# A change to a kernel

A Trainium2 kernel in Tile. Each change is traced through the code before it is run; then its result is given, and at the end why.

## The inputs

From the reference program:

~~~python
D_MODEL = 1024
BATCH = 1
SEQ = 2048
DEPTH = 1
DEC_BATCH = 8
DEC_SEQ = 16
PAST_LEN = 1024
CHUNK = 64
MIX_WIDTH = D_MODEL
RET_WIDTH = MIX_WIDTH // 2
RET_HEADS = 4
RET_HEAD_DIM = RET_WIDTH // RET_HEADS
SSM_WIDTH = MIX_WIDTH - RET_WIDTH
SSM_GROUP = 16
SSM_GROUPS = SSM_WIDTH // SSM_GROUP
SSM_STATE = 64
IN_WIDTH = 4 * RET_WIDTH + 2 * SSM_WIDTH
ROPE_BASE = 10000.0
EPS = 1e-6
DT_MIN = 1e-3
DT_MAX = 1e-1
LAMBDA_RE_MAX = -1e-4
kernel_name = "retnet_s5_parallel_heads_stream_step"
_first_inputs = setup_inputs
_narrow_inputs = setup_inputs
~~~

The reference program's inputs, by name, type and shape:

~~~text
x_prompt: float32 [1, 2048, 1024]
x_sample: float32 [8, 16, 1024]
state_ret: float32 [1, 8, 4, 128, 128]
state_ssm_re: float32 [1, 8, 32, 64]
state_ssm_im: float32 [1, 8, 32, 64]
norm_g: float32 [1, 1024]
w_in: float32 [1, 1024, 3072]
ret_norm_g: float32 [1, 4, 128]
ssm_lambda_re: float32 [1, 32, 64]
ssm_lambda_im: float32 [1, 32, 64]
ssm_log_step: float32 [1, 32]
ssm_b_re: float32 [1, 32, 64, 16]
ssm_b_im: float32 [1, 32, 64, 16]
ssm_c_re: float32 [1, 32, 16, 64]
ssm_c_im: float32 [1, 32, 16, 64]
ssm_d: float32 [1, 512]
w_glu: float32 [1, 512, 512]
b_glu: float32 [1, 512]
w_out: float32 [1, 1024, 1024]
final_norm_g: float32 [1024]
~~~

## The kernel

This version passes the check below. Parts that the changes do not touch are left out, as marked.

~~~python
import math
from contextlib import ExitStack
import numpy as np
import concourse.bass as bass
import concourse.tile as tile
from concourse import mybir
from concourse._compat import with_exitstack
# ... lines 8 to 13 stand in the diff
PSUM = bass.MemoryType.PSUM
DRAM = bass.MemoryType.DRAM
D = 1024
NK = 8
NH = 4
# ... lines 19 to 24 stand in the diff
    m, l = np.arange(128)[:, None], np.arange(128)[None, :]
    c[:, 0:128] = m <= l
    c[:, 128:256] = (m <= l) & (m // 16 == l // 16)
    t = np.arange(128)
    i = t % 16
    even = (t // 16) % 2 == 0
    for h in range(NH):
        sc = 128.0 ** -0.5
        c[:, 256 + h] = GAM[h] ** (127 - t) * sc
        c[:, 260 + h] = GAM[h] ** (15 - i) * sc
        c[:, 264 + h] = GAM[h] ** (15 - i) * sc * even
# ... lines 36 to 43 left out
    half = 64
    inv = (10000.0 ** (-np.arange(half) / half)).astype(np.float32)
    pos = np.concatenate([np.arange(2048), np.tile(1024 + np.arange(16), 8)]).astype(np.float32)
    ang = (pos[:, None] * inv[None, :]).astype(np.float32).astype(np.float64)
    rot = np.concatenate([np.cos(ang), np.sin(ang)], axis=1)
    return np.eye(128, dtype=np.float32), c.astype(np.float32), rot.astype(np.float32)
@with_exitstack
def kernel_body(ctx: ExitStack, tc: tile.TileContext, eye, cst, rot, x_prompt, x_sample, state_ret,
# ... lines 52 to 55 left out
    dma = nc.sync.dma_start
    act = nc.scalar.activation
    V = nc.vector
    G = nc.gpsimd
    mm = nc.tensor.matmul
    tr = nc.tensor.transpose
    def dap(t, off, ap):
        return bass.AP(tensor=t.tensor, offset=t.offset + off, ap=ap)
    def pool(name, bufs=1, st=ctx, **kw):
        return st.enter_context(tc.tile_pool(name=name, bufs=bufs, **kw))
    def right(name, st):
        return pool(name, st=st, side="right", reuse_waits="tile")
# ... lines 68 to 75 stand in the diff
    ud = dr.tile([512, 8, NCOL], F32, name="ud")
    gd = dr.tile([512, 8, NCOL], F32, name="gd")
    yd = dr.tile([512, 8, 280], F32, name="yd")
    od = dr.tile([17, 128, NH, 128], F32, name="od")
    td = dr.tile([32, 128, 128], F32, name="td")
    wd = dr.tile([16, 128, 4, 128], F32, name="wd")
# ... lines 82 to 101 stand in the diff
    def orow(t):
        src = y_prompt if t < 16 else y_sample
        return dap(src, (t * 128 * D) if t < 16 else 0, [[D, 128], [1, D]])
    def rsqrt_col(out, ss, eb, tmp):
# ... lines 106 to 124 stand in the diff
            p = pbank(bank, "hnps")
# ... lines 126 to 141 stand in the diff
            dma(o, self.src)
# ... lines 143 to 168 stand in the diff
        def __init__(self):
            self.off, self.named = 0, {}
        def __call__(self, name, shape, bufs=1, share=None):
            if name not in self.named:
                n = int(np.prod(shape[1:]))
                if share is None:
# ... lines 175 to 181 left out
            o = q[0] + (q[3] % q[2]) * q[1]
            q[3] += 1
            v = zf[:shape[0], o:o + q[1]]
            if len(shape) > 2:
# ... lines 186 to 223 stand in the diff
    def warm_up(n):
        for _ in range(n):
            mm(pw[:, 0:128], warm, warm, start=True, stop=True)
    warm_up(13)
    def idle(n):
        for _ in range(n):
            yield 1
    def s5_setup():
        n16 = [128, 16]
        L3 = sa("L3", [16, 3, 128])
# ... lines 234 to 242 left out
        for r, src in ((0, b_re), (1, b_im)):
            dma(Bm[:, r], dap(src, 0, [[16, 128], [2048, 16], [1, 16]]))
        for r, src in ((0, c_re), (1, c_im)):
# ... lines 246 to 252 left out
        pt = pbank("sc", "lamps")
# ... lines 254 to 265 left out
        pt = pbank("o", "hps")
# ... lines 267 to 271 left out
        pt = pbank("sc", "cps")
# ... lines 273 to 277 left out
        WS = sa("WS", [128, 6, 192], share="ws")
        def exp_(out, x, n):
            M = 12582912.0 + 127.0
            t0, t1, t2, t3 = (WS[:, i, 0:n] for i in range(4))
# ... lines 282 to 300 left out
        TH = sa("TH", [128, 12, 16])
# ... lines 302 to 310 left out
        CS = sa("CS", [128, 2, 12, 16])
        M0 = 12582912.0
        th = TH.rearrange("p a b -> p (a b)")
        cs, sn = (CS[:, i].rearrange("p a b -> p (a b)") for i in range(2))
        t0, t1, t2, t3, kf, m = (WS[:, i, :] for i in range(6))
        cq, sq = kf, m
# ... lines 317 to 332 left out
        V.scalar_tensor_tensor(t1, t1, 1.0, th, op0=OP.add, op1=OP.mult)
# ... lines 334 to 348 left out
        t0, t1, t2 = z(), z(), z()
# ... lines 350 to 403 left out
        for b4 in range(8):
# ... lines 405 to 408 left out
            for q in range(2):
                g = g0 + q
                cb = [Ct[:, r, g, None, :].to_broadcast([128, 9, 16]) for r in range(2)]
# ... lines 412 to 449 left out
            src = ka[:, 112:240]
# ... lines 451 to 461 left out
        for E, nmax, i0 in ((EB, 32, 3), (EA, 8, 8)):
# ... lines 463 to 465 left out
            while n <= nmax:
# ... lines 467 to 469 left out
                if 1 < n < nmax:
                    sh = [128, 16, n - 1]
                    ub = [CS[:, r, i, :, None].to_broadcast(sh) for r in range(2)]
                    yield from cmul(E[:, :, 0, n + 1:2 * n], E[:, :, 1, n + 1:2 * n], E[:, :, 0, 1:n], E[:, :, 1, 1:n], ub[0], ub[1], sh)
# ... lines 474 to 476 left out
    p = pbank("st", "smps")
    tr(p[:, 0:8], smalls[0:8, 0, :], ident[:8, :8])
    tr(p[:, 8:12], smalls[0:4, 1, :], ident[:4, :4])
    tr(p[:, 12:16], smalls[0:4, 2, :], ident[:4, :4])
    DT = sa("DT", [64, 8])
# ... lines 482 to 498 stand in the diff
    pend_store = []
# ... lines 500 to 507 stand in the diff
        if ci == 0 and not gate:
            nm = ("ct", "tw", "wt", "ws")[cb]
            off = sa.named[nm][0]
# ... lines 511 to 545 stand in the diff
            mm(self.pj, hl, w[:, 0, :], start=False, stop=k == NK - 1)
# ... lines 547 to 571 stand in the diff
                tr(p[:, q * 128:(q + 1) * 128], self.rot[:, q].rearrange("p a d -> p (a d)"), ident)
            self.qkT = tp.tile([128, 2, 128], F32, name="qkT", bufs=2)
            act(self.qkT, p[:, 0:256].rearrange("p (q n) -> p q n", q=2), AF.Copy)
        def r2(self):
            p = pbank("sc", "scps")
            mm(p[:, 0:128], self.qkT[:, 1, :], self.qkT[:, 0, :], start=True, stop=True)
            self.sm = tp.tile([128, 128], F32, tag="sm", name="sm", bufs=1)
# ... lines 579 to 581 left out
        def stats(self, o):
            h_ = self.h
            s = tp.tile([128, 4], F32, name="ss", bufs=2)
# ... lines 585 to 589 left out
        def r3(self):
            h_, t = self.h, self.t
# ... lines 592 to 606 left out
        def r3s_load(self):
            self.Sb = tp.tile([128, 8, 128], F32, tag="Sb", name="Sb", bufs=1)
            dma(self.Sb, dap(state_ret, self.h * 16384, [[128, 128], [65536, 8], [1, 128]]))
        def r3s(self):
            h_ = self.h
            Sb = self.Sb
# ... lines 613 to 619 left out
        def state(self, q):
            Sb = self.Sb
# ... lines 622 to 634 left out
        def r4(self):
            p = pbank("tr", "onps")
            tr(p[:, 0:128], self.on, ident)
            onT = tp.tile([128, 128], F32, name="onT", bufs=2)
            act(onT, p[:, 0:128], AF.Copy, scale=rgT[:, self.h:self.h + 1])
            self.onT = onT
        def st(self):
            dma(dap(od, self.t * 65536 + self.h * 128, [[512, 128], [1, 128]]), self.onT)
    stream, hooks = [], {}
# ... lines 644 to 704 stand in the diff
        hook(n + 13, s.r1)
        hook(n + 15, s.r2)
        if s.t < 16:
            hook(n + 21, s.r3)
            hook(n + 26, s.r4)
            hook(n + 30, s.st)
        else:
            hook(n, s.r3s_load)
            hook(n + 17, s.r3s)
            hook(n + 23, s.r3s2)
            for q in range(4):
# ... lines 716 to 729 stand in the diff
        hook(i, hns[t].stat)
# ... lines 731 to 749 stand in the diff
    class S5:
        def __init__(self, g):
            self.g = g
        def load_v(self):
            g = self.g
            x = xp.tile([128, D], F32, tag="x", name="uraw", bufs=2)
            self.ur = x[:, 0:2 * NCOL].rearrange("p (e n) -> p e n", e=2)
            self.vr = x[:, 2 * NCOL:2 * NCOL + 256].rearrange("p (e n) -> p e n", e=2)
            dma(self.vr, dap(wd, g * 65536, [[512, 128], [128, 2], [1, 128]]))
            for e in range(2):
                dma(self.ur[:, e, :], dap(ud, (2 * g + e) * 16 * 8 * NCOL, [[NCOL, 8], [8 * NCOL, 16], [1, NCOL]]))
        def load_y(self):
# ... lines 762 to 767 left out
        def split_u(self, l):
            if l == 0:
                self.U = s5("U5", [128, 2, 2, NCOL], F32R, 2)
                act(self.U[:, 0], self.ur, AF.Copy)
            else:
                V.tensor_tensor(self.U[:, 1], self.ur, self.U[:, 0].bitcast(F32), OP.subtract)
        def split_v(self, l):
            if l == 0:
                self.wv = s5("wv", [128, 2, 2, 128], F32R)
                act(self.wv[:, 0], self.vr, AF.Copy)
            else:
                V.tensor_tensor(self.wv[:, 1], self.vr, self.wv[:, 0].bitcast(F32), OP.subtract)
        def split_c(self, l):
            if l == 0:
                self.wc = s5("wc", [128, 2, 4, 128], F32R)
                act(self.wc[:, 0], self.cr, AF.Copy)
            else:
                V.tensor_tensor(self.wc[:, 1], self.cr, self.wc[:, 0].bitcast(F32), OP.subtract)
        def split_h(self, l):
            H, g = self.H, self.g
            if l == 0:
                self.hl = s5("hl", [128, 2, 2, NCOL], F32R)
                act(self.hl[:, 0], H, AF.Copy)
                G.tensor_copy(finp[:, :, g:g + 1], H[:, :, 256:257])
                for e in range(2):
                    G.tensor_copy(fins[:, e, :, g:g + 1], H[:, e, 259:281:3, None])
            else:
                V.tensor_tensor(self.hl[:, 1], H, self.hl[:, 0].bitcast(F32), OP.subtract)
        def tables(self, i):
# ... lines 797 to 800 left out
            E = self.E
# ... lines 802 to 805 left out
            ev = [E[:, r, 0:256].rearrange("p (a b) -> p a b", a=8) for r in range(2)]
# ... lines 807 to 832 left out
        def rot1(self, i):
            E = self.E
            if i == 0:
                self.t4 = [s5(f"q{j}", [128, NCOL]) for j in range(4)]
            v, e = ((0, 0), (1, 1), (1, 0), (0, 1))[i]
            V.tensor_tensor(self.t4[i][:, 1:], self.Vs[:, v, :], E[:, e, 1:], OP.mult)
        def rot2(self, i):
            t4 = self.t4
            if i == 0:
                self.Dv = s5("dh", [128, 2, NCOL])
                V.memset(self.Dv[:, :, 0:1], 0.0)
            Dv = self.Dv
            G.tensor_tensor(Dv[:, i, 1:], t4[2 * i][:, 1:], t4[2 * i + 1][:, 1:], OP.subtract if i else OP.add)
            G.tensor_copy(Dv[:, i, 257:280:3], h0[:, i, self.g::16])
        def scan(self, i):
            if i == 0:
                self.Gs = s5("Vs", [128, 2, NCOL])
            V.tensor_tensor_scan(self.Gs[:, i, :], self.Rm, self.Dv[:, i, :], 0.0, OP.mult, OP.add)
        def unrot(self, i):
            E, Gs = self.E, self.Gs
            if i == 0:
                self.t4 = [s5(f"q{j}", [128, NCOL]) for j in range(4)]
            t4 = self.t4
            V.tensor_tensor(t4[2 * i], Gs[:, 0, :], E[:, i, :], OP.mult)
            G.tensor_tensor(t4[2 * i + 1], Gs[:, 1, :], E[:, 1 - i, :], OP.mult)
        def states(self, i):
            t4 = self.t4
            if i == 0:
                self.H = s5("dh", [128, 2, NCOL])
            e, r = i // 2, i % 2
            q = slice(e * 64, (e + 1) * 64)
            V.tensor_tensor(self.H[r * 64:r * 64 + 64, e, :], t4[2 * r][q], t4[2 * r + 1][q], OP.add if r else OP.subtract)
# ... lines 865 to 873 left out
            self.ys = ubp.tile([128, 560], F32, tag="ub", name="ysb", bufs=2).rearrange("p (e n) -> p e n", e=2)
            for e in range(2):
                act(self.ys[:, e, :], self.py[e][:, 0:280], AF.Copy)
        def gelu1(self):
            self.gw = s5("gw", [128, 2, 280])
            act(self.gw, self.ys, AF.Square, scale=0.044715 ** 0.5)
        def gelu2(self):
            V.scalar_tensor_tensor(self.gw, self.gw, 1.0, self.ys, op0=OP.add, op1=OP.mult)
        def gelu3(self):
            act(self.gw, self.gw, AF.Tanh, scale=0.7978845608028654)
        def gelu4(self):
            V.scalar_tensor_tensor(self.ys, self.gw, 1.0, self.ys, op0=OP.add, op1=OP.mult)
        def store(self):
            for e in range(2):
# ... lines 888 to 966 stand in the diff
        def loadz(self):
            t = self.t
# ... lines 969 to 1000 stand in the diff
            G.tensor_tensor(z, th, self.g[:, cb, :], OP.mult)
# ... lines 1002 to 1033 stand in the diff
                    sh = dict(t=8)
                    mv = m[:, 4 + cb, :, :].rearrange("p l (j t) -> p l j t", t=8)
                    act(mv[:, 0], z, AF.Copy)
                    V.tensor_tensor(mv[:, 1], z, mv[:, 0].bitcast(F32), OP.subtract)
                else:
                    mv = m[:, 4 + cb, :, :].rearrange("p l (b h t) -> p l b h t", h=2, t=8)
                    for hf in range(2):
                        z = zbuf[0][:, cb, :, 257 + hf:257 + hf + 22:3].rearrange("p t b -> p b t")
# ... lines 1042 to 1048 stand in the diff
            for k in range(NK):
                w = wo[hf][k].t
                mm(p, m[:, k, 0, :], w[:, 0, cw], start=k == 0, stop=False)
                mm(p, m[:, k, 0, :], w[:, 1, cw], start=False, stop=False)
                mm(p, m[:, k, 1, :], w[:, 0, cw], start=False, stop=k == NK - 1)
            if lo == 0:
                self.s = zp.tile([128, 8], F32, name="fs", bufs=2)
                self.r = zp.tile([128, D], F32, name="res", bufs=2)
            V.tensor_tensor(self.x[:, c], p, self.x[:, c], OP.add)
            act(self.r[:, c], self.x[:, c], AF.Square, scale=1.0 / 32.0, accum_out=self.s[:, i:i + 1])
# ... lines 1059 to 1064 left out
        def last(self):
# ... lines 1066 to 1078 left out
            act(self.r[:, 0:512], x[:, 0:512], AF.Copy, scale=s[:, 5:6])
            nc.scalar.dma_start(dap(y_sample, 0, [[D, 128], [1, 512]]), self.r[:, 0:512])
        def store(self):
            dma(orow(self.t), self.r)
    outs = [Out(t) for t in range(17)]
    hook(G0 + 44, outs[0].load)
    hook(G0 + 46, outs[1].load)
    hook(G0 + 58, outs[0].split_o)
    dma(C, cst)
    for t in range(8):
        for k in range(NK):
            def slot(t=t, k=k):
# ... lines 1091 to 1117 stand in the diff
        if t + 1 < 17:
            outs[t + 1].split()
        if t == 16:
            outs[15].store()
            outs[16].last()
# ... lines 1123 to 1125 left out
        if t > 0:
            outs[t - 1].store()
# ... lines 1128 to 1136 left out
def kernel(**inputs):
# ... lines 1138 to 1143 left out
    eye, cst, rot = host_constants()
    arrays, args = {}, []
    for name, a in [("eye", eye), ("cst", cst), ("rot", rot)] + [(n, inputs[n]) for n in _INS]:
        a = _np.ascontiguousarray(a)
        arrays[f"in_{name}_dram"] = a
        args.append(nc.dram_tensor(f"in_{name}_dram", a.shape, _mybir.dt.from_np(a.dtype), kind="ExternalInput").ap())
    for i, shape in enumerate(_OUTS):
        args.append(nc.dram_tensor(f"out_{i}_dram", shape, _mybir.dt.float32, kind="ExternalOutput").ap())
# ... lines 1152 to 1155 left out
~~~

## The check

Each version is built for the chip and then run in the instruction-level simulator with its race detector on. The run must end, and the outputs must be finite and agree with the reference within bounds. A version can fail by a data race, a semaphore race, a deadlock, NaN or inf, wrong values, a read of memory that it has not written, or a refusal by the build. The simulator fills memory that was never written with NaN and refuses most reads of bytes that still belong to an earlier tile. Tile gives a tile its slot at its first write; tiles of one tag take their slots in the order in which the code first writes them, while other ready work may be reordered; a deadlock over slots is found when the kernel is built.

## Change 1, to the kernel above

~~~diff
--- before.py
+++ after.py
@@ -8,6 +8,7 @@
 F32 = mybir.dt.float32
 F32R = mybir.dt.float32r
 BF16 = mybir.dt.bfloat16
+F16 = mybir.dt.float16
 I32 = mybir.dt.int32
 AF = mybir.ActivationFunctionType
 OP = mybir.AluOpType
@@ -19,6 +20,7 @@
 EPS = 1e-6
 NCOL = 281
 CW = 128 * 2 + 24 + NCOL + 16
+HS = 1024.0
 GAM = [1.0 - 2.0 ** (-5.0 - h) for h in range(NH)]
 def host_constants():
     c = np.zeros((128, CW), np.float64)
@@ -68,8 +70,6 @@
     dr = pool("dr", space=DRAM)
     ps = pool("ps", space=PSUM)
     per = pool("per")
-    stM = ctx.enter_context(ExitStack())
-    mid = right("mid", stM)
     ctx.enter_context(tc.manual_schedule())
     def pbank(tag, name):
         return ps.tile([128, 512], F32, tag=tag, name=name, bufs=2 if tag in ("pj", "aux") else 1)
@@ -82,20 +82,20 @@
     C = per.tile([128, CW], F32, name="C")
     ident = per.tile([128, 128], F32, name="ident")
     cmask, smask = C[:, 0:128], C[:, 128:256]
-    vsp, vss, vse, vso = (C[:, 256 + 4 * i:260 + 4 * i] for i in range(4))
     ebp, ebs = C[:, 272:276], C[:, 276:280]
     scanm = C[:, 280:280 + NCOL]
     diag16 = C[:64, 280 + NCOL:]
-    half_ = per.tile([128, 2], F32, name="half_")
+    half_ = per.tile([128, 3], F32, name="half_")
     epsc = half_[:, 0:1]
     nhalf = half_[:, 1:2]
+    epsh = half_[:, 2:3]
     V.memset(epsc, EPS)
     V.memset(nhalf, -0.5)
-    R1 = per.tile([128, 9, NK, 2, 128], F32R, name="R1")
-    rots = mid.tile([128, 9, 128], F32, name="rots")
+    V.memset(epsh, EPS / HS ** 2)
     gcol = per.tile([128, 20], F32, name="gcol")
+    ones = per.tile([128, 128], F32, name="ones")
+    V.memset(ones, 1.0)
     ngT, rgT, bgT, fdT = gcol[:, 0:8], gcol[:, 8:12], gcol[:, 12:16], gcol[:, 16:20]
-    EB = mid.tile([128, 16, 2, 32], F32, name="EB")
     def xrow(t):
         src = x_prompt if t < 16 else x_sample
         return dap(src, (t * 128 * D) if t < 16 else 0, [[D, 128], [1, D]])
@@ -106,19 +106,17 @@
         G.tensor_tensor(tmp, ss, eb, OP.add)
         G.tensor_tensor(out, tmp, nhalf, OP.pow)
     class Hn:
-        def __init__(self, t, slot, pl):
-            self.t, self.slot, self.pl = t, slot, pl
+        def __init__(self, t):
+            self.t = t
         def load(self, buf=None):
-            self.x = self.pl.tile([128, D], F32, tag="x", name="xt", bufs=2) if buf is None else buf()
+            self.x = xp.tile([128, D], F32, tag="x", name="xt", bufs=2) if buf is None else buf()
             dma(self.x, xrow(self.t))
-        def angles(self):
-            dma(rots[:, self.slot, :], dap(rot, self.t * 128 * 128, [[128, 128], [1, 128]]))
         def stat(self):
-            s = self.pl.tile([128, 4], F32, tag="xs", name="xs", bufs=3)
+            s = xp.tile([128, 4], F32, tag="xs", name="xs", bufs=3)
             self.s = s
-            j = R1[:, self.slot, 0:4, :, :].rearrange("p k l n -> p (k l n)")
-            act(j, self.x, AF.Square, scale=1.0 / 32.0, accum_out=s[:, 0:1])
-            rsqrt_col(s[:, 2:3], s[:, 0:1], epsc, s[:, 1:2])
+            j = R1[:, self.t, 0:4, :, :].rearrange("p k l n -> p (k l n)")
+            act(j, self.x, AF.Square, scale=1.0 / (32.0 * HS), accum_out=s[:, 0:1])
+            rsqrt_col(s[:, 2:3], s[:, 0:1], epsh, s[:, 1:2])
         def norm(self):
             V.tensor_scalar(self.x, self.x, self.s[:, 2:3], None, OP.mult)
         def half(self, q, bank="aux"):
@@ -126,16 +124,22 @@
             for j in range(4):
                 k = 4 * q + j
                 tr(p[:, j * 128:(j + 1) * 128], self.x[:, k * 128:(k + 1) * 128], ident)
-            hh = R1[:, self.slot, 4 * q:4 * q + 4, 0, :]
+            hh = R1[:, self.t, 4 * q:4 * q + 4, 0, :]
             pv = p.rearrange("p (k n) -> p k n", k=4)
             act(hh, pv, AF.Copy)
-            V.tensor_tensor(R1[:, self.slot, 4 * q:4 * q + 4, 1, :], pv, hh.bitcast(F32), OP.subtract)
+            V.tensor_tensor(R1[:, self.t, 4 * q:4 * q + 4, 1, :], pv, hh, OP.subtract)
     wr = pool("wr", bufs=3)
+    nraw = [0]
+    def rawtile():
+        nraw[0] += 1
+        i = (nraw[0] - 1) % 8
+        pl = wr if i < 3 or wr2[0] is None else wr2[0]
+        return pl.tile([128, 512], F32, tag="raw", name="raw")
     class Ws:
-        def __init__(self, src, dst, scale=None):
-            self.src, self.dst, self.scale = src, dst, scale
-        def load(self, raw=None):
-            self.raw = wr.tile([128, 512], F32, tag="raw", name="raw") if raw is None else raw
+        def __init__(self, src, dst, scale=None, group=None):
+            self.src, self.dst, self.scale, self.group = src, dst, scale, group
+        def load(self):
+            self.raw = rawtile()
             o = self.raw
             if len(self.src.ap) == 3:
                 o = o.rearrange("p (a b) -> p a b", b=128)
@@ -143,26 +147,60 @@
         def split(self):
             d = self.dst() if callable(self.dst) else self.dst
             self.t = d
-            if self.scale is not None:
-                act(d[:, 0, :], self.raw, AF.Copy, scale=self.scale)
-                V.scalar_tensor_tensor(d[:, 1, :], self.raw, self.scale, d[:, 0, :].bitcast(F32),
-                                       op0=OP.mult, op1=OP.subtract)
+            hi = d[:, 0, :] if self.group else d[:, 0, :].bitcast(F32)
+            sc = self.group.gs[:, self.scale:self.scale + 1] if self.group else self.scale
+            if sc is not None:
+                act(d[:, 0, :], self.raw, AF.Copy, scale=sc)
+                V.scalar_tensor_tensor(d[:, 1, :], self.raw, sc, hi, op0=OP.mult, op1=OP.subtract)
             else:
                 act(d[:, 0, :], self.raw, AF.Copy)
-                V.tensor_tensor(d[:, 1, :], self.raw, d[:, 0, :].bitcast(F32), OP.subtract)
+                V.tensor_tensor(d[:, 1, :], self.raw, hi, OP.subtract)
+    class Group:
+        def __init__(self, srcs, h_=None):
+            self.ws = [Ws(src, wtile, k, self) for k, src in enumerate(srcs)]
+            self.h = h_
+            self.gs = None
+        def square(self, k):
+            if self.gs is None:
+                self.c = per.tile([128, 24], F32, tag="gc", name="gc", bufs=2)
+                self.gs, self.ss = self.c[:, 0:8], self.c[:, 8:16]
+            j = wr.tile([128, 512], BF16, name="wj", bufs=1)
+            act(j, self.ws[k].raw, AF.Square, scale=ngT[:, k:k + 1], accum_out=self.ss[:, k:k + 1])
+        def scale(self, bank="aux"):
+            c = self.c
+            p = pbank(bank, "nps")
+            mm(p[:, 0:8], ones, self.ss, start=True, stop=True)
+            n2, hb, eb = c[:, 16:17], c[:, 17:18].bitcast(I32), c[:, 18:20].bitcast(I32)
+            V.tensor_reduce(n2, p[:, 0:8], mybir.AxisListType.X, OP.add)
+            V.tensor_scalar(hb, n2.bitcast(I32), 24, None, OP.logical_shift_right)
+            V.tensor_scalar(eb[:, 0:1], hb, -1.0, 204.0, OP.mult, OP.add)
+            V.tensor_scalar(eb[:, 1:2], hb, 50.0 - math.log2(HS), None, OP.add)
+            V.tensor_scalar(c[:, 20:22].bitcast(I32), eb, 23, None, OP.logical_shift_left)
+            self.inv = c[:, 21:22]
+            V.tensor_scalar(self.gs, ngT, c[:, 20:21], None, OP.mult)
+            if self.h is not None:
+                self.vs = per.tile([128, 4], F32, tag="hv", name="hv", bufs=2)
+                V.tensor_scalar(self.vs, C[:, 256 + self.h:272 + self.h:4], self.inv, None, OP.mult)
     def pump(gen, n=1):
         for _ in range(n):
             if next(gen, None) is None:
                 return
-    stB = ctx.enter_context(ExitStack())
-    ring = pool("ring", bufs=12)
-    stT = ctx.enter_context(ExitStack())
-    pt_ = pool("pt", st=stT)
+    stR, stT = (ctx.enter_context(ExitStack()) for _ in range(2))
+    wr = pool("wr", bufs=3)
+    xp = pool("xp")
+    ubp = pool("ubp")
+    pt_ = pool("pt")
+    EB = pt_.tile([128, 16, 2, 32], F32, name="EB")
     EA = pt_.tile([128, 16, 2, 9], F32, name="EA")
     h0 = pt_.tile([128, 2, 128], F32, name="h0")
     R8 = pt_.tile([128, 16], F32, name="R8")
     finp = pt_.tile([128, 2, 16], F32, name="finp")
     fins = pt_.tile([128, 2, 8, 16], F32, name="fins")
+    R1 = right("hn", stR).tile([128, 17, NK, 2, 128], F16, name="R1")
+    ring = pool("ring", bufs=16, st=stR, side="right")
+    rots = right("rots", stT).tile([128, 17, 128], F32, name="rots")
+    tp = right("tp", stT)
+    wr2 = [pool("wr2", bufs=5, st=stT, side="right")]
     stP = ctx.enter_context(ExitStack())
     zf = pool("setup", st=stP).tile([128, 8112], F32, name="zf")
     class Carve:
@@ -186,38 +224,35 @@
                 ax = "abcde"[:len(shape) - 1]
                 v = v.rearrange(f"p ({' '.join(ax)}) -> p {' '.join(ax)}", **{a: d for a, d in zip(ax, shape[1:])})
             return v
-    xp = right("xp", stB)
-    ubp = right("ubp", stB)
-    tp = right("tp", stB)
     sa = Carve()
     for nm, n_ in (("ct", 576), ("wt", 512), ("tw", 576), ("ws", 1152), ("cw", 1024), ("Bm2", 1024)):
         sa(nm, [128, n_])
-    first_raw = [sa.named[nm][0] + 512 * i for nm in ("ws", "cw", "Bm2") for i in range(2)]
-    wtile = lambda: ring.tile([128, 2, 512], F32R, tag="w", name="w")
-    chunks = [((0, 1), 0, 0), ((2, 3), 2, 33), ((4, 5, 6, 7), 4, 65), ((8, 9, 10), 0, 129), ((11, 12, 13), 3, 177), ((14, 15, 16), 6, 225)]
-    hns = {t: Hn(t, s0 + i, xp) for ts, s0, _ in chunks for i, t in enumerate(ts)}
-    def ug_ws(gate):
-        return [Ws(dap(w_in, k * 128 * 3072 + (2560 if gate else 2048), [[3072, 128], [1, 512]]), wtile, ngT[:, k:k + 1])
-                for k in range(NK)]
-    def head_ws(h_):
-        return [Ws(dap(w_in, k * 128 * 3072 + h_ * 128, [[3072, 128], [512, 4], [1, 128]]), wtile, ngT[:, k:k + 1])
-                for k in range(NK)]
-    wu = ug_ws(False)
+    wtile = lambda: ring.tile([128, 2, 512], F16, tag="w", name="w")
+    chunks = [((0, 1), 0), ((2, 3), 33), ((4, 5, 6, 7), 65), ((8, 9, 10), 129), ((11, 12, 13), 177), ((14, 15, 16), 225)]
+    hns = {t: Hn(t) for t in range(17)}
+    def ug_group(gate):
+        return Group([dap(w_in, k * 128 * 3072 + (2560 if gate else 2048), [[3072, 128], [1, 512]]) for k in range(NK)])
+    def head_group(h_):
+        return Group([dap(w_in, k * 128 * 3072 + h_ * 128, [[3072, 128], [512, 4], [1, 128]]) for k in range(NK)], h_)
+    gu = ug_group(False)
+    wu = gu.ws
     smalls = sa("smalls", [32, 4, 128], share="wt")
     hns[0].load()
+    dma(smalls[0:8, 0, :], dap(norm_g, 0, [[128, 8], [1, 128]]))
+    dma(ident, eye)
+    wu[0].load()
+    wu[1].load()
     hns[1].load()
-    dma(ident, eye)
-    dma(smalls[0:8, 0, :], dap(norm_g, 0, [[128, 8], [1, 128]]))
     dma(smalls[0:4, 1, :], dap(ret_norm_g, 0, [[128, 4], [1, 128]]))
     dma(smalls[0:4, 2, :], dap(b_glu, 0, [[128, 4], [1, 128]]))
     dma(smalls[0:8, 3, 0:64], dap(ssm_d, 0, [[64, 8], [1, 64]]))
     Sst = tp.tile([128, NH, 2, 128], F32, name="Sst", bufs=1)
     spare_x = [lambda: tp.tile([128, D], F32, tag="Sb", name="xs_", bufs=1),
                lambda: Sst.rearrange("p h a e -> p (h a e)")]
-    for k in range(NK):
-        wu[k].load(zf[:, first_raw[k]:first_raw[k] + 512] if k < 6 else None)
-        if k in (3, 5):
-            hns[2 + k // 4].load(spare_x[k // 4])
+    for k in range(2, NK):
+        wu[k].load()
+    hns[2].load(spare_x[0])
+    hns[3].load(spare_x[1])
     warm = sa("ct", [128, 576])[:, 0:128]
     V.memset(warm, 0.0)
     pw = pbank("pj", "warm")
@@ -482,17 +517,25 @@
     tr(p[:64, 16:24], smalls[0:8, 3, 0:64], ident[:8, :8])
     warm_up(2)
     hns[0].stat()
-    hns[1].stat()
     act(gcol[:, 0:16], p[:, 0:16], AF.Copy)
     act(DT, p[:64, 16:24], AF.Copy)
     hns[0].norm()
+    gu.square(0)
+    gu.square(1)
+    hns[0].half(0, "aux")
+    hns[0].half(1, "tr")
+    hns[1].stat()
     hns[1].norm()
+    gu.square(2)
+    gu.square(3)
+    gu.square(4)
+    hns[1].half(0, "aux")
+    hns[1].half(1, "st")
+    for k in range(5, NK):
+        gu.square(k)
+    gu.scale()
     wu[0].split()
-    hns[0].half(0, "aux")
-    hns[1].half(0, "tr")
     wu[1].split()
-    hns[0].half(1, "aux")
-    hns[1].half(1, "st")
     V.tensor_scalar(bgT, bgT, 0.5, None, OP.mult)
     hns[4].load()
     hns[5].load()
@@ -500,8 +543,8 @@
     def flush_store(keep=0):
         while len(pend_store) > keep:
             pend_store.pop(0)()
-    def evac(ci, cb, gate, pj):
-        ts, _, i0 = chunks[ci]
+    def evac(ci, cb, grp, gate, pj):
+        ts, i0 = chunks[ci]
         nt = len(ts)
         W = nt * 16 + (1 if i0 == 0 else 0)
         npr, o = nt * 16, 0
@@ -511,35 +554,40 @@
             ub = zf[:, off:off + 512].rearrange("p (s j) -> p s j", s=8)
         else:
             ub = ubp.tile([128, 560], F32, tag="ub", name="ub", bufs=2)[:, 0:512].rearrange("p (s j) -> p s j", s=8)
-        fn = AF.Silu if gate else AF.Copy
         dst = gd if gate else ud
+        if gate:
+            ev = lambda o_, i_: act(o_, i_, AF.Silu, scale=grp.inv)
+        elif cb % 2:
+            ev = lambda o_, i_: act(o_, i_, AF.Copy, scale=grp.inv)
+        else:
+            ev = lambda o_, i_: V.tensor_scalar(o_, i_, grp.inv, None, OP.mult)
         if i0 == 0:
             V.memset(ub[:, :, 0:1], 0.0)
             o = 1
         if 16 in ts:
             npr, W = 32, 56
             V.memset(ub[:, :, 32:56].rearrange("p s (b h) -> p s b h", h=3)[:, :, :, 0:1], 0.0)
-        act(ub[:, :, o:o + npr].rearrange("p s j -> p j s"), pj[:, :npr * 8].rearrange("p (j s) -> p j s", s=8), fn)
+        ev(ub[:, :, o:o + npr].rearrange("p s j -> p j s"), pj[:, :npr * 8].rearrange("p (j s) -> p j s", s=8))
         if 16 in ts:
             for hf in range(2):
-                act(ub[:, :, 33 + hf:33 + hf + 22:3].rearrange("p s b -> p b s"),
-                    pj[:, 256:384].rearrange("p (b h s) -> p b h s", h=2, s=8)[:, :, hf, :], fn)
+                ev(ub[:, :, 33 + hf:33 + hf + 22:3].rearrange("p s b -> p b s"),
+                   pj[:, 256:384].rearrange("p (b h s) -> p b h s", h=2, s=8)[:, :, hf, :])
         pend_store.append(lambda: dma(dap(dst, cb * 128 * 8 * NCOL + i0, [[8 * NCOL, 128], [NCOL, 8], [1, W]]), ub[:, :, 0:W]))
-    def ug_mm(o, w, k, cb, s0, nt):
-        hh = R1[:, s0:s0 + nt, k, 0, :]
-        hl = R1[:, s0:s0 + nt, k, 1, :]
+    def ug_mm(o, w, k, cb, t0, nt):
+        hh = R1[:, t0:t0 + nt, k, 0, :]
+        hl = R1[:, t0:t0 + nt, k, 1, :]
         c = slice(cb * 128, (cb + 1) * 128)
         ov = o[:, :nt * 128].rearrange("p (t n) -> p t n", t=nt)
         mm(ov, w[:, 0, c], hh, start=k == 0, stop=False)
         mm(ov, w[:, 0, c], hl, start=False, stop=False)
         mm(ov, w[:, 1, c], hh, start=False, stop=k == NK - 1)
     class Step:
-        def __init__(self, h_, t, slot, ws):
-            self.h, self.t, self.slot, self.ws = h_, t, slot, ws
+        def __init__(self, h_, t, grp):
+            self.h, self.t, self.grp, self.ws = h_, t, grp, grp.ws
         def proj(self, k):
             if k == 0:
                 self.pj = pbank("pj", "pj")
-            hh, hl = R1[:, self.slot, k, 0, :], R1[:, self.slot, k, 1, :]
+            hh, hl = R1[:, self.t, k, 0, :], R1[:, self.t, k, 1, :]
             w = self.ws[k].t
             mm(self.pj, hh, w[:, 0, :], start=k == 0, stop=False)
             mm(self.pj, hh, w[:, 1, :], start=False, stop=False)
@@ -547,25 +595,26 @@
         def r0(self):
             h_, t = self.h, self.t
             pj = self.pj
-            ct = rots[:, self.slot, 0:64]
-            st_ = rots[:, self.slot, 64:128]
+            ct = rots[:, t, 0:64]
+            st_ = rots[:, t, 64:128]
+            inv, vs = self.grp.inv, self.grp.vs
             A = tp.tile([128, 2, 2, 64], F32, tag="A", name="A", bufs=1)
             Pm = tp.tile([128, 2, 2, 64], F32, tag="Pm", name="Pm", bufs=1)
             for o, c in ((Pm, st_), (A, ct)):
-                V.tensor_tensor(o.rearrange("p q a d -> p (q a) d"), pj[:, 0:256].rearrange("p (q d) -> p q d", q=4),
-                                c[:, None, :].to_broadcast([128, 4, 64]), OP.mult)
+                V.scalar_tensor_tensor(o.rearrange("p q a d -> p (q a) d"), pj[:, 0:256].rearrange("p (q d) -> p q d", q=4),
+                                       inv, c[:, None, :].to_broadcast([128, 4, 64]), op0=OP.mult, op1=OP.mult)
             self.rot = tp.tile([128, 2, 2, 64], F32, name="rot", bufs=2)
             for a in range(2):
                 G.tensor_tensor(self.rot[:, :, a, :], A[:, :, a, :], Pm[:, :, 1 - a, :], OP.add if a else OP.subtract)
             self.vt = tp.tile([128, 128], F32, name="vt", bufs=2)
-            vs = vsp if t < 16 else vss
-            act(self.vt, pj[:, 256:384], AF.Copy, scale=vs[:, h_:h_ + 1])
+            i = 0 if t < 16 else 1
+            act(self.vt, pj[:, 256:384], AF.Copy, scale=vs[:, i:i + 1])
             if t == 16:
                 self.v2 = tp.tile([128, 2, 128], F32, name="v2", bufs=1)
-                act(self.v2[:, 0, :], pj[:, 256:384], AF.Copy, scale=vse[:, h_:h_ + 1])
-                act(self.v2[:, 1, :], pj[:, 256:384], AF.Copy, scale=vso[:, h_:h_ + 1])
+                act(self.v2[:, 0, :], pj[:, 256:384], AF.Copy, scale=vs[:, 2:3])
+                act(self.v2[:, 1, :], pj[:, 256:384], AF.Copy, scale=vs[:, 3:4])
             self.gg = tp.tile([128, 128], F32, name="gg", bufs=2)
-            act(self.gg, pj[:, 384:512], AF.Silu)
+            act(self.gg, pj[:, 384:512], AF.Silu, scale=inv)
         def r1(self):
             p = pbank("tr", "qkps")
             for q in range(2):
@@ -644,61 +693,59 @@
     def hook(i, f):
         hooks.setdefault(max(int(i), 0), []).append(f)
     groups = []
-    def add_group(ws, first, last):
-        groups.append((ws, first, last))
-    def add_ug(cis, gate, ws):
+    def add_group(grp, first, last):
+        groups.append((grp, first, last))
+    def add_ug(gate, grp):
+        ws = grp.ws
         first = len(stream)
-        for ci in cis:
-            ts, s0, _ = chunks[ci]
-            nt = len(ts)
+        for ci, (ts, _) in enumerate(chunks):
+            t0, nt = ts[0], len(ts)
             if ci == 0 and not gate:
                 banks = {}
-                def slot(k, s0=s0, nt=nt, banks=banks):
+                def slot(k, t0=t0, nt=nt, banks=banks):
                     if k == 0:
                         for cb, q in enumerate(("pj", "pj", "sc", "o")):
                             banks[cb] = pbank(q, "ups")
                     for cb in range(4):
-                        ug_mm(banks[cb], ws[k].t, k, cb, s0, nt)
+                        ug_mm(banks[cb], ws[k].t, k, cb, t0, nt)
                 for k in range(NK):
                     stream.append(lambda k=k, slot=slot: slot(k))
                 for cb in range(4):
-                    hook(len(stream) - 1, lambda cb=cb, ci=ci, banks=banks: evac(ci, cb, gate, banks[cb]))
+                    hook(len(stream) - 1, lambda cb=cb, ci=ci, banks=banks: evac(ci, cb, grp, gate, banks[cb]))
+                hook(len(stream) + 3, flush_store)
                 continue
             for cb in range(4):
                 cur = {}
-                def slot(k, cb=cb, s0=s0, nt=nt, cur=cur):
+                def slot(k, cb=cb, t0=t0, nt=nt, cur=cur):
                     if k == 0:
                         cur[0] = pbank("pj", "ups")
-                    ug_mm(cur[0], ws[k].t, k, cb, s0, nt)
+                    ug_mm(cur[0], ws[k].t, k, cb, t0, nt)
                 for k in range(NK):
                     stream.append(lambda k=k, slot=slot: slot(k))
-                hook(len(stream) - 1, lambda cb=cb, ci=ci, cur=cur: evac(ci, cb, gate, cur[0]))
+                hook(len(stream) - 1, lambda cb=cb, ci=ci, cur=cur: evac(ci, cb, grp, gate, cur[0]))
                 hook(len(stream) + 4, flush_store)
-        add_group(ws, first, len(stream) - NK)
+        add_group(grp, first, len(stream) - NK)
     seq = []
     def add_head(h_, tiles):
-        ws = head_ws(h_)
+        grp = head_group(h_)
         first = len(stream)
         for t in tiles:
-            st_ = Step(h_, t, hns[t].slot, ws)
+            st_ = Step(h_, t, grp)
             st_.at = len(stream)
             seq.append(st_)
             for k in range(NK):
                 stream.append(lambda k=k, st_=st_: st_.proj(k))
-        add_group(ws, first, len(stream) - NK)
-    add_ug((0, 1, 2), False, wu)
-    add_ug((0, 1, 2), True, ug_ws(True))
+        add_group(grp, first, len(stream) - NK)
+    add_ug(False, gu)
     B0 = len(stream)
     for h_ in range(NH):
-        add_head(h_, range(8))
-    C0 = len(stream)
-    add_ug((3, 4, 5), False, ug_ws(False))
-    C1 = len(stream)
-    add_ug((3, 4, 5), True, ug_ws(True))
+        add_head(h_, [0, 1, 2, 3, 4, 5, 6, 7, 16] + list(range(8, 16)))
     D0 = len(stream)
-    for h_ in range(NH):
-        add_head(h_, [16] + list(range(8, 16)))
+    add_ug(True, ug_group(True))
     G0 = len(stream)
+    SP0 = 290
+    C1 = SP0 + 14
+    PER = 35
     for s in seq:
         n = s.at
         hook(n + 7, s.r0)
@@ -716,14 +763,12 @@
                 hook(n + 18 + 2 * q, lambda s=s, q=q: s.state(q))
             hook(n + 28, s.r4)
             hook(n + 31, s.st)
-    def prep(t, i, load, lat=9):
+    def prep(t, i, lat, gap=2):
         hn = hns[t]
-        if load is not None:
-            hook(load, hn.load)
         hook(i, hn.stat)
         hook(i + 4, hn.norm)
         hook(i + lat, lambda: hn.half(0))
-        hook(i + lat + 2, lambda: hn.half(1))
+        hook(i + lat + gap, lambda: hn.half(1))
     for k in range(2, NK):
         hook((0, 0, 1, 2, 3, 4)[k - 2], wu[k].split)
     for t, i, j in ((2, 1, 4), (3, 3, 6)):
@@ -731,19 +776,16 @@
         hook(i + 1, hns[t].norm)
         hook(j, lambda t=t: hns[t].half(0))
         hook(j, lambda t=t: hns[t].half(1))
-    hook(7, lambda: hns[6].load(spare_x[0]))
-    hook(8, lambda: hns[7].load(spare_x[1]))
-    for t, i, lat in ((4, 7, 12), (5, 8, 16), (6, 14, 15), (7, 19, 15)):
-        prep(t, i, None, lat)
-    for t in range(8):
-        hook(64 + 4 * t, hns[t].angles)
-    prep(16, B0 + 40, B0 + 20)
-    hook(B0 + 41, hns[16].angles)
-    for i in range(8):
-        t = 8 + i
-        n = B0 + 24 * 8 + 8 * i
-        prep(t, n + 8, n - 1)
-        hook(n + 20, hns[t].angles)
+    for t, i, lat in ((4, 7, 12), (5, 8, 16), (6, 14, 15), (7, 19, 15),
+                      (8, 42, 9), (9, 49, 9), (10, 56, 9), (11, 72, 10), (12, 79, 10), (13, 87, 9),
+                      (14, 104, 10), (15, 112, 10), (16, 119, 10)):
+        prep(t, i, lat)
+    for t, i, sp_ in ((6, 7, 0), (7, 8, 1), (8, 22, None), (9, 27, None), (10, 32, 0), (11, 37, 1), (12, 54, None),
+                      (13, 61, None), (14, 68, 0), (15, 85, 1), (16, 93, None)):
+        hook(i, lambda t=t, sp_=sp_: hns[t].load(None if sp_ is None else spare_x[sp_]))
+    for i in range(5):
+        t, n = 4 * i, 1 if i == 4 else 4
+        hook(64 + 14 * i, lambda t=t, n=n: dma(rots[:, t:t + n, :], dap(rot, t * 16384, [[128, 128], [16384, n], [1, 128]])))
     sp = [None]
     def s5(name, shape, dt=F32, bufs=1):
         return sp[0].tile(shape, dt, tag=name, name=name, bufs=bufs)
@@ -888,79 +930,63 @@
                 dma(dap(yd, (2 * self.g + e) * 16 * 8 * 280, [[280, 8], [8 * 280, 16], [1, 280]]), self.ys[:, e, :])
     gps = [S5(g) for g in range(16)]
     for g, q in enumerate(gps):
-        n = C1 + 10 + 20 * g
-        hook(n - 12, q.load_v)
-        hook(n + 2, q.load_y)
-        for i, j in enumerate((-4, -3)):
-            hook(n + j, lambda q=q, i=i: q.split_v(i))
-        for i, j in enumerate((-4, -3)):
-            hook(n + j, lambda q=q, i=i: q.split_u(i))
-        for i, j in enumerate((-1, 0, 1, 2, 3)):
-            hook(n + j, lambda q=q, i=i: q.tables(i))
-        hook(n + 3, q.v)
-        for i, j in enumerate((4, 5, 6, 7)):
-            hook(n + j, lambda q=q, i=i: q.rot1(i))
-        for i, j in enumerate((8, 10)):
-            hook(n + j, lambda q=q, i=i: q.rot2(i))
-        for i, j in enumerate((10, 11)):
-            hook(n + j, lambda q=q, i=i: q.scan(i))
-        for i, j in enumerate((12, 13)):
-            hook(n + j, lambda q=q, i=i: q.unrot(i))
-        for i, j in enumerate((15, 16, 17, 18)):
-            hook(n + j, lambda q=q, i=i: q.states(i))
-        for i, j in enumerate((19, 21)):
-            hook(n + j, lambda q=q, i=i: q.split_c(i))
-        for i, j in enumerate((20, 22)):
-            hook(n + j, lambda q=q, i=i: q.split_h(i))
-        hook(n + 27, q.y)
-        hook(n + 27, q.out)
-        hook(n + 28, q.gelu1)
-        hook(n + 29, q.gelu2)
-        hook(n + 31, q.gelu3)
-        hook(n + 33, q.gelu4)
-        hook(n + 35, q.store)
-    S5END = C1 + 10 + 20 * 15 + 40
+        n = C1 + PER * g
+        hook(n - 18, q.load_v)
+        hook(n + 3, q.load_y)
+        for f, at in ((q.split_v, (-7, -5)), (q.split_u, (-6, -4)), (q.tables, (-2, 0, 2, 4, 6)), (q.rot1, (7, 8, 10, 12)),
+                      (q.rot2, (14, 17)), (q.scan, (18, 20)), (q.unrot, (21, 23)), (q.states, (26, 27, 29, 31)),
+                      (q.split_c, (28, 32)), (q.split_h, (33, 36))):
+            for i, j in enumerate(at):
+                hook(n + j, lambda f=f, i=i: f(i))
+        hook(n + 5, q.v)
+        hook(n + 41, q.y)
+        hook(n + 41, q.out)
+        hook(n + 43, q.gelu1)
+        hook(n + 45, q.gelu2)
+        hook(n + 48, q.gelu3)
+        hook(n + 51, q.gelu4)
+        hook(n + 54, q.store)
+    S5END = C1 + PER * 15 + 56
     def ssm_states():
         pt = pbank("aux", "fps")
         for r in range(2):
             tr(pt[:16, r * 128:(r + 1) * 128], finp[:, r, :], ident)
         for r in range(2):
             tr(pt[:, 256 + r * 128:384 + r * 128], fins[:, r].rearrange("p b g -> p (b g)"), ident)
-        so = tp.tile([128, 4, 128], F32, tag="Sb", name="so", bufs=1)
+        so = s5("E5", [128, 2, NCOL]).rearrange("p r n -> p (r n)")[:, 0:512].rearrange("p (a b) -> p a b", a=4)
         act(so[:16, 0:2, :], pt[:16, 0:256].rearrange("p (r n) -> p r n", r=2), AF.Copy)
         act(so[:, 2:4, :], pt[:, 256:512].rearrange("p (r n) -> p r n", r=2), AF.Copy)
         for r, (dp, ds) in enumerate(((hre_prompt, hre_sample), (him_prompt, him_sample))):
             for e in range(2):
                 dma(dap(dp, e * 64, [[128, 16], [1, 64]]), so[:16, e, r * 64:(r + 1) * 64])
                 dma(dap(ds, e * 64, [[128, 128], [1, 64]]), so[:, 2 + e, r * 64:(r + 1) * 64])
-    hook(S5END - 4, ssm_states)
-    R1f = R1.rearrange("p a k l n -> p (a k l n)")
+    hook(S5END - 12, ssm_states)
     wo = [[Ws(dap(w_out, k * 128 * D + hf * 512, [[D, 128], [1, 512]]),
-              wtile if hf == 0 else R1f[:, 2048 + 1024 * k:3072 + 1024 * k].rearrange("p (l n) -> p l n", l=2),
-              0.25 if k >= 4 else None)
+              lambda: zp.tile([128, 2, 512], F32R, tag="wo", name="wo", bufs=16), 0.25 if k >= 4 else None)
            for k in range(NK)] for hf in range(2)]
-    wgl = [Ws(dap(w_glu, k * 128 * 512, [[512, 128], [1, 512]]), wtile) for k in range(4)]
-    a = seq[-9].at
+    wgl = [Ws(dap(w_glu, k * 128 * 512, [[512, 128], [1, 512]]),
+              lambda k=k: s5(("U5", "U5", "wc", "hl")[k], [128, 2, 512], F32R, (2, 2, 1, 1)[k])) for k in range(4)]
     plan = []
     for i in range(1, len(groups)):
-        ws = groups[i][0]
+        grp = groups[i][0]
         _, f0, l0 = groups[i - 1]
-        for k in range(4):
-            plan.append((f0 + (l0 - f0) * (k + 1) // 5, ws[k]))
-        for k in range(4, 8):
-            plan.append((l0 + 2 * k - 7, ws[k]))
-    _, f0, l0 = groups[-1]
+        if i == 1:
+            ld, sq, sc, sp_ = 46, 70, 122, [126 + 4 * k for k in range(8)]
+        else:
+            ld, sq, sc, sp_ = f0 + 8, f0 + 26, f0 + 72, [f0 + 78 + 7 * k for k in range(8)]
+        for k in range(8):
+            hook(ld + (4 if i == 1 else 5) * k, grp.ws[k].load)
+            hook(sq + 5 * k, lambda grp=grp, k=k: grp.square(k))
+            hook(sp_[k], grp.ws[k].split)
+        hook(sc, grp.scale)
     for k in range(4):
-        plan.append((f0 + 4 * k + 4, wgl[k]))
+        plan.append((S5END + 1 + 3 * k, wgl[k]))
     for k in range(8):
-        plan.append((a + 24 + 4 * k + 2, wo[1][k]))
-    for k in range(8):
-        plan.append((G0 + 6 * k + 4, wo[0][k]))
-    plan.sort(key=lambda q: q[0])
+        for hf in range(2):
+            plan.append((G0 + 4 + 3 * (2 * k + hf), wo[hf][k]))
     for j, (n, w) in enumerate(plan):
         hook(max(n - 12, plan[j - 3][0] if j > 2 else 7), w.load)
         hook(n, w.split)
-    zhl = [R1f[:, 10240 + 2240 * i:12480 + 2240 * i].rearrange("p (k l n) -> p k l n", k=4, l=2) for i in range(2)]
     class Glu:
         def __init__(self, t):
             self.t = t
@@ -969,32 +995,38 @@
             dma(zbuf[0][:, :, t, :], dap(yd, t * 280, [[8 * 280, 128], [128 * 8 * 280, 4], [1, 280]]))
         def loadg(self):
             t = self.t
-            pl, tg = ((xp, "x") if t < 2 else (tp, "Sb") if t == 2 else (zp, "i1"))
-            self.g = pl.tile([128, 4, 280], F32, tag=tg, name="gt", bufs=1 if t == 2 else 2)
+            pl, tg = (xp, "x") if t < 2 else (zp, "i1")
+            self.g = pl.tile([128, 4, 280], F32, tag=tg, name="gt", bufs=2)
             dma(self.g, dap(gd, t * NCOL + 1, [[8 * NCOL, 128], [128 * 8 * NCOL, 4], [1, 280]]))
         def split(self):
-            z = zbuf[0][:, :, self.t, :]
-            hl = zhl[self.t % 2]
-            act(hl[:, :, 0, :], z, AF.Copy)
-            V.tensor_tensor(hl[:, :, 1, :], z, hl[:, :, 0, :].bitcast(F32), OP.subtract)
+            t = self.t
+            if t % 2:
+                m = zp.tile([128, 4, 2, 280], F32R, tag="mh", name="zhl", bufs=2)
+                self.hl = [m[:, k] for k in range(4)]
+                act(m[:, :, 0, :], zbuf[0][:, :, t, :], AF.Copy)
+                V.tensor_tensor(m[:, :, 1, :], zbuf[0][:, :, t, :], m[:, :, 0, :].bitcast(F32), OP.subtract)
+                return
+            self.hl = [s5(tg, [128, 2, 280], F32R) for tg in ("E5", "gw", "Vs", "dh")]
+            for k, h in enumerate(self.hl):
+                z = zbuf[0][:, k, t, :]
+                act(h[:, 0, :], z, AF.Copy)
+                V.tensor_tensor(h[:, 1, :], z, h[:, 0, :].bitcast(F32), OP.subtract)
         def mmul(self, k2):
             cb, k0 = k2 // 2, 2 * (k2 % 2)
-            hl = zhl[self.t % 2]
             if k0 == 0:
                 self.p = pbank("pj", "glps")[:, 0:280]
             p = self.p
             c = slice(cb * 128, (cb + 1) * 128)
             for k in (k0, k0 + 1):
-                wt = wgl[k].t
-                mm(p, wt[:, 0, c], hl[:, k, 0, :], start=k == 0, stop=False)
-                mm(p, wt[:, 0, c], hl[:, k, 1, :], start=False, stop=False)
-                mm(p, wt[:, 1, c], hl[:, k, 0, :], start=False, stop=k == 3)
+                wt, hl = wgl[k].t, self.hl[k]
+                mm(p, wt[:, 0, c], hl[:, 0, :], start=k == 0, stop=False)
+                mm(p, wt[:, 0, c], hl[:, 1, :], start=False, stop=False)
+                mm(p, wt[:, 1, c], hl[:, 0, :], start=False, stop=k == 3)
         def gate(self, k2):
             if k2 % 2 == 0:
                 return
             cb = k2 // 2
-            pl, tg = (tp, ("A", "Pm")[cb % 2]) if self.t < 3 else (zp, "th")
-            th = pl.tile([128, 280], F32, tag=tg, name="th", bufs=1 if self.t < 3 else 3)
+            th = s5(f"q{cb}", [128, 280])
             act(th, self.p, AF.Tanh, scale=0.25, bias=bgT[:, cb:cb + 1])
             z = zbuf[0][:, cb, self.t, :]
             V.scalar_tensor_tensor(th, th, 1.0, z, op0=OP.add, op1=OP.mult)
@@ -1002,32 +1034,31 @@
     zbuf = [None]
     glus = [Glu(t) for t in range(8)]
     for t in range(8):
-        hook(S5END + 1 + (3 * t if t < 2 else 14 + 6 * t), glus[t].loadz)
-    hook(G0 - 6, glus[0].split)
+        hook(S5END + 1 + (2 * t if t < 2 else 4 + 5 * t), glus[t].loadz)
+    hook(G0 - 3, glus[0].split)
     hook(G0 + 1, glus[1].split)
-    hook(G0 - 20, glus[0].loadg)
-    hook(G0 - 14, glus[1].loadg)
+    hook(S5END + 4, glus[0].loadg)
+    hook(S5END + 6, glus[1].loadg)
     for t in range(6):
         hook(G0 + 8 * t + 7, glus[t + 2].split)
-        hook(G0 + (1, 24, 25, 33, 41, 49)[t], glus[t + 2].loadg)
-    mh = [R1f[:, 10240 + 2048 * i:12288 + 2048 * i].rearrange("p (k l n) -> p k l n", k=8, l=2) for i in range(2)]
+        hook(G0 + (1, 2, 18, 26, 34, 42)[t], glus[t + 2].loadg)
     class Out:
         def __init__(self, t):
             self.t = t
         def load(self):
             self.o = zp.tile([128, 4, 128], F32, name="ot", bufs=2)
             dma(self.o, dap(od, self.t * 65536, [[512, 128], [128, 4], [1, 128]]))
-            self.x = zp.tile([128, D], F32, name="xo", bufs=2)
+            self.x = xp.tile([128, D], F32, tag="x", name="xo", bufs=2)
             dma(self.x, xrow(self.t))
         def split_o(self):
-            m = mh[self.t % 2]
+            m = self.m = zp.tile([128, 8, 2, 128], F32R, tag="mh", name="mh", bufs=2)
             act(m[:, 0:4, 0, :], self.o, AF.Copy)
             V.tensor_tensor(m[:, 0:4, 1, :], self.o, m[:, 0:4, 0, :].bitcast(F32), OP.subtract)
         def split(self):
             t = self.t
-            m = mh[t % 2]
             if t > 0:
                 self.split_o()
+            m = self.m
             for cb in range(4):
                 if t < 16:
                     z = zbuf[0][:, cb, :, 16 * t:16 * t + 16].rearrange("p t j -> p j t")
@@ -1042,7 +1073,7 @@
                         act(mv[:, 0, :, hf, :], z, AF.Copy)
                         V.tensor_tensor(mv[:, 1, :, hf, :], z, mv[:, 0, :, hf, :].bitcast(F32), OP.subtract)
         def mmul(self, i, lo, hi):
-            m = mh[self.t % 2]
+            m = self.m
             hf, n, c = lo // 512, hi - lo, slice(lo, hi)
             cw = slice(lo - 512 * hf, hi - 512 * hf)
             p = pbank("aux" if i % 2 else "pj", "outps")[:, 0:n]
@@ -1091,27 +1122,27 @@
                 glus[t].mmul(k)
                 glus[t].gate(k)
             stream.append(slot)
-    npump = 1
+    zp = None
     for i, slot in enumerate(stream):
-        if i == G0 + 24:
-            stB.close()
-            stM.close()
+        if i == D0 + 40:
+            wr2[0] = None
+            stT.close()
+        if i == G0:
+            stR.close()
             zp = right("zp", ctx)
         slot()
         for f in hooks.pop(i, ()):
             f()
         if i == S5END:
-            stP.close()
-            stT.close()
             zbuf[0] = pool("zb").tile([128, 4, 8, 280], F32, name="zb")
-        if i >= 40 and i % 2 == 0:
+        if 34 <= i < SP0 and i % 10 not in (1, 4, 7):
             pump(setup)
-        if i == C0:
+        if i == SP0:
             assert next(setup, None) is None
             stP.close()
             sp[0] = pool("s5", st=stP)
     assert not hooks, hooks
-    fg = zp.tile([128, D], F32, name="fg")
+    fg = zp.tile([128, D], F32, tag="i1", name="fg", bufs=2)
     dma(fg, dap(final_g, 0, [[0, 128], [1, D]]))
     outs[0].split()
     for t in range(17):
~~~

### Trace

1. The hunks, in order.
- Constants: `F16`, `HS = 1024.0`.
- Pools: `stM` and `mid` go. `half_` gains `epsh`; `ones` is new; `R1`, `rots`, `EB` move.
- `Hn`: indexed by `t`, tags `x` and `xs` in `xp`, Square scale 1/(32·HS), subtract reads `hh` without a bitcast.
- `wr = pool("wr", bufs=3)` stays as context; `rawtile` and `Group` (tags `gc`, `hv`, `wj`, bank `aux`) are new; `Ws.split` takes a group scale.
- Pool block: `ring` and `stB` lines replaced; a second `wr = pool("wr", bufs=3)`, then `xp`, `ubp`, `pt`, `hn` (`R1` [128,17,8,2,128] F16), `ring` (16), `rots` (17), `tp`, `wr2` (5).
- First loads: all eight `wu[k].load()` go through `rawtile`.
- Prologue: `gu.square`, `gu.scale` come before the splits.
- `evac`, `Step`: scale by `grp.inv`, `grp.vs`; `ug_mm` is indexed by `t0`.
- Stream: u, four heads, gate; new hook positions for `prep`, S5, weights.
- `ssm_states`, `wo`, `wgl`, `Glu`, `Out`: tiles move to s5 tags and `zp` tags `wo`, `mh`, `i1`.
- Main loop: `stT` closes at D0+40, `stR` at G0; new pump condition; `fg` takes tag `i1`.

2. Stream positions. `add_ug(False)`: chunk 0 gives 8 slots, five chunks give 32 each, so B0 = 168. Four heads of 17×8 = 136 give D0 = 712. The gate group has 6×32 = 192, so G0 = 904. C1 = 304, S5END = 304+525+56 = 885, which is before G0. `stT.close()` falls at 752. The last step starts at 704 and its `st` hook is at 734, so `tp` is not used after closing.

3. Two pools named `wr`. The diff keeps the first line and adds a second. The first pool never gives a tile, because `rawtile` reads the name late and sees the second. Whether the builder accepts a repeated pool name is not shown, and the Trainium skill does not say.

4. Raw slots. Can eight raws be live until their splits? `i < 3` goes to `wr` (3), i = 3..7 to `wr2` (5). Each group loads exactly eight, so calls 1–8 are `gu`, 9–16 head 0, up to 41–48 for the gate. `gu` splits end at hook 4; head 0 loads from 46 and splits at 126–154; head 1 loads at 176–211 and splits at 246–295; head 2 loads from 312. The gate loads at 584–619 and splits at 654–703, before `wr2[0] = None` at 752. After that `wgl` and `wo` share three `wr` slots, and each load sits at or after `plan[j - 3][0]`, hooked after that split. Slots suffice.

5. Ring, 16 slots. Head 0 takes slots 8–15 while `gu` runs to 167. Head 1 splits from 246 into the slots of `gu`. Head 2 splits from 382 into head 0's slots, last read at 303. No cycle forms.

6. Tags `gc` and `hv`, two each. Head 1's `gc` is first written at 194, replacing that of `gu`, last read by `evac` at 167. Head 2's is written at 330; head 0's `inv` is last read in `r0` at 296+7 = 303. `hv` of head 2 is written at 376, also after 303. `n2`, `hb`, `eb`, `c[:, 20:22]` are each written before their read. The reduce has one PSUM input. `50.0 - math.log2(HS)` is 40.0.

7. Values. With n2 about 2^(2hb−126), the scale has exponent field 204−hb, so it is 2^(77−hb) and the norm bound 2^(hb−62.5) becomes about 2^14.5, under the fp16 limit. `inv` has field hb+40, so 2^(hb−87); the product is 2^−10 = 1/HS. In `stat`, ss = mean(x²)/HS², `epsh` matches, so the normed x is multiplied by 1024, and |x| below 64 sigma fits fp16. The Square junk in `R1` is overwritten by `half(0)` and `half(1)`. The scaling is consistent.

8. Tile readiness. Chunk 1 starts at 8 (tiles 2, 3 ready at 4, 6), chunk 2 at 40 (tile 7 at 34, 36), chunk 3 at 72 (tile 10 at 65, 67), chunk 4 at 104 (tile 13 at 96, 98), chunk 5 at 136 (tile 16 at 129, 131). Tag `x`: tile 8 loads at 22 after tile 4's last half at 21; 9 at 27 after 26; 12 at 54 after 53; 13 at 61 after 60; 16 at 93 after 91. Spare 0: 32 after 31, 68 after 67. Spare 1: 37 after 36, 85 after 84. `rots` loads cover 0–3, 4–7, 8–11, 12–15, 16 by hook 120, ahead of 175.

9. Pumps. From 34 to 289 there are 256 slots, seven in ten pumped, about 179. The old code had slots 40 to C0 = 96+128+256 = 480, even only, about 221. Does `assert next(setup, None) is None` hold at 290? The yield count lies in lines left out.

10. Tag `ub`, two slots. `out` at n+41 takes a slot that `store` at n+54 reads. During the gate pass `evac` runs at 719, 727, 735, every 8, with `flush_store` 5 later. For g = 11, n = 689: `ys` is written at 730 and stored at 743. With the slots taken in strict rotation, 719 takes A, 727 B, 730 A, 735 B, and the `evac` at 743 takes A. At slot 743 the `evac` hook was registered before `q.store`, so it comes first. With a free pool, B was flushed at 740 and serves. For the gate, the write is a ScalarE activation, and the store waits only on `gelu4` at 740, which needs `gelu3` at 737, earlier on ScalarE. No cycle either way. For g = 12: `ys` 765, `gelu3` 772, store 778; `evac` at 767, 775, flush at 772. The 775 write waits at worst for the DMA at 778, which depends on nothing after 775. For g = 13: `ys` 800, `evac` 807 and 815; chunk 3 starts at 808, and `gelu3` is at 807 after the `evac`, which needs only the slot of 799, flushed at 804. In rotation, 799 A, 800 B, 807 A, 815 B after the store at 813. For g = 15: `ys` 870, `evac` 871 and 879; `gelu3` 877, store 883. The `V.memset` of chunk 5 at 879 is a VectorE write issued before `gelu4` at 870+10 = 880, also VectorE. In rotation 863 A, 870 B, 871 A, 879 B: the memset waits for the store of `ys`, which waits for `gelu4` behind it on the same engine under `manual_schedule`. That is a cycle in strict rotation. Under allocation from the free pool, A was flushed at 876 and serves, and the cycle does not form. The scheduler is described as allocating from a free pool, so the cycle is possible, not established.

11. SBUF per partition near slot 200, in KiB: `R1` 68, `ring` 32, `rots` 8.5, `wr2` 10, `wr` 6+1, `xp` 8, `ubp` 4.4, `zf` 31.7, `pt` about 7.4, `per` about 3.6, printed `tp` tags about 16. The sum is about 196, under 208. At G0: `wo` 64, `mh` 2×8.75, `zb` 35, `i1` 8.75, `res` 8, `ot` 4, base about 31, s5 roughly 35. This is near 203, but several s5 shapes are left out, so the byte total cannot be formed.

12. Late phase. `wgl` takes `U5`, `U5`, `wc`, `hl` from 886, after g = 15's `y` at 870. `so` takes `E5` at 873; `glus[0].split` at 901 follows its DMAs. `zbuf` exists from 885, first load at 886. `mh` goes to odd `Glu` at G0+1, +15, +31, +47, each read within 8t..8t+7; `split_o` at G0+58 takes the slot of t = 5. `outs[0].load` at G0+44 takes `x` after `gt` 0 and 1 are read by G0+15. The gate stores end at 908; `loadg` at 889 reads all columns of `gd`, yet chunk 5's cb 2 and 3 are evacuated at 895 and 903 and stored at 900 and 908.

13. That ordering is followed. `glus[0].loadg` at S5END+4 = 889 reads `gd` rows of all four cb, columns 1..280. The stores for columns 225..280 come at 884 (cb 0), 892, 900, 908. So at 889 cb 1–3 of those columns are not yet written; dependencies follow program order, so the read precedes the writes. `glus[1]` at 891, `glus[2]` at 905 and `glus[3]` at 906 also read early. `gd` is a fresh DRAM tile, and no other line writes these columns.

14. Weighing. The early read of `gd` is certain on every schedule: unwritten DRAM, filled with NaN, which, unless the read is refused, lands in `self.g`, multiplies into `z` and reaches the outputs of tiles 14–16. The build risks of steps 3, 9, 10 and 11 would come earlier but rest on unseen lines or on builder behaviour that is not shown. The forecast is a failure by a read of never-written memory, seen either as a refused read or as NaN.

Verdict before the run: it reads memory that it has not written, or goes out of bounds (chance of passing: 7 in 100).

### Result

The version produced NaN or inf.

~~~text
NonfiniteError: gd_66 has 21504 nan elements, 15%
~~~

## Trying a fix

Step 13 found it: the message's 21504 NaN elements are cb 1, 2 and 3 times 128 rows times 56 columns, 15% of the 143360 that `glus[0].loadg` reads from `gd` at 889. All stores must precede the loads, and the loads must precede the gate at 905.

~~~diff
--- before.py
+++ after.py
@@ -1038,6 +1038,7 @@
     hook(G0 - 3, glus[0].split)
     hook(G0 + 1, glus[1].split)
-    hook(S5END + 4, glus[0].loadg)
-    hook(S5END + 6, glus[1].loadg)
+    hook(G0 - 1, flush_store)
+    hook(G0, glus[0].loadg)
+    hook(G0, glus[1].loadg)
     for t in range(6):
         hook(G0 + 8 * t + 7, glus[t + 2].split)
~~~

The last `evac` is hooked at 903 before the added flush, so all `gd` stores are issued before the loads at 904, 905 and 906. The first gate slot that uses `self.g` is 905. No tile or byte is added, and tag `x` keeps its order. What remains is a fault that the NaN hid, such as a late slot order or fp16 accuracy; a pass is the more likely result. Chance of passing: 80 in 100.

The patched version passed the check.

The run confirms the order: stores issued by 903, gate loads from 904 (not run on a chip). The patch cures the fault. It gives up the early issue of two loads: `glus[0].loadg` now comes one slot before `gate` at 905. "the loads must precede the gate at 905" holds for `glus[0].loadg` alone, as `glus[1]` first gates at 913. The flush at 908 now finds an empty list. The added flush and the moved loads were not tested apart; by the slots, the flush alone leaves the loads at 889 and 891, and the moved loads alone still come before the flush at 908.

## Why change 1 failed

The rule comes from the code order and the check: a load issued before its store does not wait for it, and the unwritten part of `gd`, a DRAM tile, reads as NaN. In the earlier kernel 288 head slots followed the gate pass, so `loadg` at `G0 - 20` came after every store.

A chip would be harmed: stale DRAM contents would multiply into `z` (from the code; not run).

The trace in hindsight. Step 13 decided it, and its slots and columns hold.

Step 9 is false: "C0 = 96+128+256 = 480, even only, about 221". The old C0 was 72+96+256 = 424, giving 193 pumps against 179 now. Step 7 is false in "overwritten by `half(0)` and `half(1)`": the junk covers k 0..3, which `half(0)` alone rewrites. Step 10 is false in "For the gate, the write is a ScalarE activation" at slot 743: that `evac` belongs to chunk 0, where `i0 == 0`, so its first write is `V.memset(ub[:, :, 0:1], 0.0)` on VectorE; `gelu4` at 740 comes earlier on that engine, so no cycle forms there either. Step 11 is false in "printed `tp` tags about 16": they add up to about 18.5 KiB, `Sst` and `Sb` being 4 KiB each, so its sum near slot 200 is about 199, still under 208.

Steps 9 and 11 rested on left-out lines, steps 3 and 10 on unknown builder behaviour. The kernel built and ran, which settles the repeated `wr` name, the assert, the space and the `ub` cycle at 879; the patched version keeps that memset. Step 14's "reaches the outputs of tiles 14–16" is not shown by a run, since the message stops at `gd`.

To carry over. When a change moves a pass that writes a DRAM scratch tile, or the loads that read it, in a slot-and-hook schedule, recount for each load of that tile the slot of the last deferred store into the range it reads, and check that the load is issued after it.
